# A change to a kernel

A Trainium2 kernel in Tile. Each change is traced through the code before it is run; then its result is given, and at the end why.

## The inputs

From the reference program:

~~~python
D_MODEL = 1024
BATCH = 1
SEQ = 512
DEPTH = 2
ROPE_THETA = 500000.0
EPS = 1e-6
NEG = -1e30
Q_BLOCK = 128
GROUP_WIDTH = D_MODEL // 4
D_MIX = 4 * GROUP_WIDTH
MLA_HEADS = 4
MLA_NOPE = 64
MLA_ROPE = 32
MLA_QK = MLA_NOPE + MLA_ROPE
MLA_V = GROUP_WIDTH // MLA_HEADS
MLA_Q_RANK = 256
MLA_KV_RANK = 128
CONV_WIDTH = 3
SG_CHUNK = 128
SG_GROUPS = 4
SG_GDIM = GROUP_WIDTH // SG_GROUPS
MOBA_HEADS = 4
MOBA_HD = GROUP_WIDTH // MOBA_HEADS
MOBA_ROT = MOBA_HD // 4
MOBA_BLOCK = 256
MOBA_TOPK = 3
SPLIT_SIZES = (
    MLA_Q_RANK, MLA_KV_RANK, MLA_ROPE, GROUP_WIDTH,
    GROUP_WIDTH, GROUP_WIDTH, GROUP_WIDTH, GROUP_WIDTH,
    GROUP_WIDTH, GROUP_WIDTH, GROUP_WIDTH,
    GROUP_WIDTH, GROUP_WIDTH, GROUP_WIDTH, GROUP_WIDTH,
)
D_IN = 3488
kernel_name = "hybrid_parallel_mla_conv_sgmlp_moba"
_drawn_inputs = setup_inputs
def setup_inputs(seed: int = 0) -> dict:
    key = jax.random.key(seed)
    ks = jax.random.split(key, 24)
    L, D, GW = DEPTH, D_MODEL, GROUP_WIDTH
    f32 = jnp.float32
    def nrm(k, shape, scale):
        return jax.random.normal(k, shape, f32) * scale
    def gain(k, shape):
        return 1.0 + 0.05 * jax.random.normal(k, shape, f32)
    x = jax.random.normal(ks[0], (BATCH, SEQ, D), f32)
    offset = jax.random.randint(ks[1], (BATCH, 1), 0, 4096, dtype=jnp.int32)
    positions = (offset + jnp.arange(SEQ, dtype=jnp.int32)[None, :]).astype(jnp.int32)
    return {
        "x": x,
        "positions": positions,
        "norm_g": gain(ks[2], (L, D)),
        "w_in": nrm(ks[3], (L, D, D_IN), D ** -0.5),
        "mla_q_norm_g": gain(ks[4], (L, MLA_Q_RANK)),
        "mla_w_uq": nrm(ks[5], (L, MLA_Q_RANK, MLA_HEADS * MLA_QK), MLA_Q_RANK ** -0.5),
        "mla_kv_norm_g": gain(ks[6], (L, MLA_KV_RANK)),
        "mla_w_ukv": nrm(ks[7], (L, MLA_KV_RANK, MLA_HEADS * (MLA_NOPE + MLA_V)), MLA_KV_RANK ** -0.5),
        "mla_q_g": gain(ks[8], (L, MLA_QK)),
        "mla_k_nope_g": gain(ks[9], (L, MLA_NOPE)),
        "mla_k_rope_g": gain(ks[10], (L, MLA_ROPE)),
        "conv_w": nrm(ks[11], (L, CONV_WIDTH, GW), CONV_WIDTH ** -0.5),
        "sg_ln_g": gain(ks[12], (L, GW)),
        "sg_ln_b": nrm(ks[13], (L, GW), 0.02),
        "sg_w": nrm(ks[14], (L, SG_GROUPS, SG_CHUNK, SG_CHUNK), SG_CHUNK ** -0.5),
        "sg_b": 1.0 + nrm(ks[15], (L, SG_GROUPS, SG_CHUNK), 0.1),
        "moba_q_g": gain(ks[16], (L, MOBA_HD)),
        "moba_k_g": gain(ks[17], (L, MOBA_HD)),
        "w_out": nrm(ks[18], (L, D_MIX, D), D_MIX ** -0.5),
    }
def setup_inputs(seed=0):
    import zlib
    import numpy as np
    out = dict(_drawn_inputs(seed))
    spreads = {}
    factors = {'mla_q_norm_g': 8.0,
     'mla_kv_norm_g': 8.0,
     'mla_q_g': 8.0,
     'mla_k_nope_g': 8.0,
     'mla_k_rope_g': 8.0,
     'sg_ln_g': 4.139,
     'sg_ln_b': 8.0,
     'moba_q_g': 8.0,
     'moba_k_g': 8.0}
    for name, (base, spread) in spreads.items():
        noise = np.random.default_rng([zlib.crc32(name.encode()), seed]).standard_normal(out[name].shape)
        drawn = base * np.exp(spread * noise) if base else spread * noise
        out[name] = __import__('jax').numpy.asarray(drawn.astype(out[name].dtype))
    for name, factor in factors.items():
        out[name] = (out[name] * factor).astype(out[name].dtype)
    return out
~~~

## The kernel

This version passes the check below. Parts that the changes do not touch are left out, as marked.

~~~python
from contextlib import ExitStack
import heapq
import math
import concourse.bass as bass
import concourse.tile as tile
from concourse import mybir
from concourse.masks import make_identity
from concourse._compat import with_exitstack
F32 = mybir.dt.float32
F32R = mybir.dt.float32r
I32 = mybir.dt.int32
AF = mybir.ActivationFunctionType
ALU = mybir.AluOpType
AX = mybir.AxisListType
P = 128
S = 512
NT = S // P
D = 1024
KT = D // P
DEPTH = 2
D_IN = 3488
GW = 256
EPS = 1e-6
BIG = 1e30
THETA = 500000.0
TWO_PI = 6.283185307179586
NRAW, NW, NT2 = 2, 6, 11
WSLACK = 300.0
AHEAD, URGENT, VSLACK = 4, 2, 300.0
NWARM, FILL, FILLEND = 5, 0.9, 15000.0
MIXT, MIXLAG, ROWT, COLT = 44000.0, 2000.0, 36000.0, 17500.0
KSPLIT, HMEAN = 6, 0.0
PAIRS = {}
LOPRIO = -5
ROPEB, ROPES = 400.0, 1500.0
EARLY = ('sq0', 'sq1', 'sq2')
YORDER, YCUT = (2, 3, 0, 1, 4, 6, 5, 7), 6
WORDER = (1, 0, 2, 3)
SEVEN = (0, 1)
STOK = (1,)
SPROD = ("p11", "p21", "p3", "p4", "p2", "p1", "p22")
SSUMS = {"p3": 0, "p2": 1, "p1": 2, "p22": 0}
SEQ1 = ['p11', 'ga0', 'p21', 'p3', 'p4', 'p2', 'ga1', 'p1', 'ch0', 'p22', 'cc0', 'gd0', 'cb0', 'su0', 'gd1', 'gb0', 'ch1', 'cc1', 'cb1', 'su1', 'gc0', 'gb1', 'gc1']
K0, K1, KK = (2, 3, 0, 1), (4, 5, 6, 7), (0, 2, 3, 1)
ZPROD = ("b11", "t3", "b21", "t4", "t2", "t1", "b22")
TS0 = 62000.0
SGLOAD = 'p4'
TAIL = ((0, 256), (256, 512))
C_CQ, C_KV, C_GA, C_CH, C_CB, C_CC, C_GB = 0, 256, 416, 672, 928, 1184, 1440
C_SU, C_SV, C_GC, C_MQ, C_MK, C_MV, C_GD = 1696, 1952, 2208, 2464, 2720, 2976, 3232
def dram(ap, offset, pattern):
    return bass.AP(tensor=ap.tensor, offset=ap.offset + offset, ap=pattern)
def split_const(v, bits):
    e = math.floor(math.log2(abs(v))) + 1
    q = 2.0 ** (e - bits)
    a = round(v / q) * q
    return a, v - a
class Event:
    def __init__(self):
        self.t, self.waiters = None, []
class Order:
    def __init__(self):
        self.now = 0.0
        self.clk = {"A": 0.0, "V": 0.0, "G": 0.0, "D": 0.0}
        self.heap, self.seq = [], 0
        self.pe_end, self.fill_until, self.fill = 0.0, 0.0, None
    def spawn(self, gen, due=None, prio=0):
        heapq.heappush(self.heap, (self.now if due is None else due, prio, self.seq, gen))
        self.seq += 1
    def set(self, ev, t):
        ev.t = t
        for prio, gen in ev.waiters:
            self.spawn(gen, self.now, prio)
        ev.waiters = []
    def resume(self, prio, gen):
        try:
            w = next(gen)
        except StopIteration:
            return
        if isinstance(w, Event):
            if w.t is None:
                w.waiters.append((prio, gen))
            else:
                self.spawn(gen, self.now, prio)
        else:
            self.spawn(gen, w, prio)
    def run(self):
        while self.heap:
            due = [x for x in self.heap if x[0] <= self.now]
            if not due:
                self.now = self.heap[0][0]
                continue
            x = min(due, key=lambda y: (y[1], y[0], y[2]))
            self.heap.remove(x)
            heapq.heapify(self.heap)
            self.resume(x[1], x[3])
class Slots:
    def __init__(self, order, n, make):
        self.o, self.make, self.free = order, make, [0.0] * n
        self.ev = []
    def get(self, ch, *a):
        if self.free:
            self.free.sort()
            t = self.free.pop(0)
        else:
            e = Event()
            self.ev.append(e)
            yield e
            t = e.slot
        ch.t = max(ch.t, t)
        return self.make(*a)
    def put(self, ch):
        if self.ev:
            e = self.ev.pop(0)
            e.slot = ch.t
            self.o.set(e, self.o.now)
        else:
            self.free.append(ch.t)
LAT, PELAT, SLACK, PEMARGIN = 130.0, 220.0, 300.0, 80.0
def run_now(gen):
    try:
        next(gen)
    except StopIteration as e:
        return [e.value]
def free_size(ap):
    n = 1
    for d in ap.shape[1:]:
        n *= d
    return n
class Chain:
    def __init__(self, o, t=None):
        self.o = o
        self.t = o.now if t is None else t
        self.pe_t = None
        self.slack, self.lazy = SLACK, False
    def _emit(self, e, cost, f, a, k):
        while max(self.t, self.o.clk[e] if self.lazy else 0.0) > self.o.now + self.slack:
            yield max(self.t, self.o.clk[e] if self.lazy else 0.0) - self.slack
        self.o.clk[e] = max(self.o.clk[e], self.t, self.o.now) + cost
        self.t = self.o.clk[e] + LAT
        f(*a, **k)
    def act(self, f, *a, **k):
        extra = sum(1 for x in ("accum_out", "scale", "bias") if x in k and not isinstance(k[x], float))
        return self._emit("A", 93 + 0.834 * free_size(a[1]) + 93 * extra, f, a, k)
    def dve(self, f, *a, **k):
        src = k["in0"] if "in0" in k else a[1]
        ptr = 61 if "scalar" in k and not isinstance(k["scalar"], float) else 0
        return self._emit("V", 68 + ptr + 1.047 * free_size(src), f, a, k)
    def dve_fast(self, f, *a, **k):
        return self._emit("V", 130 + 0.525 * free_size(a[0]), f, a, k)
    def pool(self, f, *a, **k):
        return self._emit("G", 290 + 2.0 * free_size(a[0]), f, a, k)
    def pow(self, f, *a, **k):
        return self._emit("G", 400 + 165 * free_size(a[0]), f, a, k)
    def pe(self, cost, f, *a, **k):
        if self.t != self.pe_t:
            while self.t + PEMARGIN > self.o.now:
                yield self.t + PEMARGIN
        if self.o.now < self.o.fill_until:
            for _ in range(int((self.o.now - self.o.pe_end) * FILL / (700.0 if self.o.now < 9000.0 else 220.0))):
                self.o.fill()
        self.o.now += cost
        self.o.pe_end = self.o.now
        self.t = self.pe_t = self.o.now + PELAT
        f(*a, **k)
    def wait(self, ev):
        while ev.t is None:
            yield ev
        self.t = max(self.t, ev.t)
def cost(n):
    return max(n / 2.4, 107.0) + 2.0
@with_exitstack
def hybrid_trunk(ctx: ExitStack, tc: tile.TileContext, x, positions, norm_g, w_c, w_f, w_t, w_o, mla_q_norm_g,
# ... lines 174 to 176 left out
    V, A, G, PE = nc.vector, nc.scalar, nc.gpsimd, nc.tensor
    cst = ctx.enter_context(tc.tile_pool(name="cst", bufs=1))
    lay = ctx.enter_context(tc.tile_pool(name="lay", bufs=1))
    big = ctx.enter_context(tc.tile_pool(name="big", bufs=1))
    rawp = ctx.enter_context(tc.tile_pool(name="rawp", bufs=NRAW))
    wsp = ctx.enter_context(tc.tile_pool(name="wsp", bufs=NW))
    t2p = ctx.enter_context(tc.tile_pool(name="t2p", bufs=NT2))
    wk = ctx.enter_context(tc.tile_pool(name="wk", bufs=1))
    v4p = ctx.enter_context(tc.tile_pool(name="v4p", bufs=4))
    tkp = ctx.enter_context(tc.tile_pool(name="tkp", bufs=2))
    pp = ctx.enter_context(tc.tile_pool(name="pp", bufs=1))
    sm = ctx.enter_context(tc.tile_pool(name="sm", bufs=8))
    ps = ctx.enter_context(tc.tile_pool(name="ps", bufs=1, space=bass.MemoryType.PSUM))
    dr = ctx.enter_context(tc.tile_pool(name="dr", bufs=1, space=bass.MemoryType.DRAM))
    ctx.enter_context(tc.manual_schedule())
    o = Order()
    def psum_slots(tag, n):
        return Slots(o, n, lambda name: ps.tile([P, S], F32, tag=tag, bufs=n, name=name))
    accS, trS, sS = psum_slots("acc", 3), psum_slots("tr", 2), psum_slots("s", 3)
    t2S = Slots(o, NT2, lambda name, dt=F32: t2p.tile([P, S], dt, tag="t2", name=name))
    v4S = Slots(o, 4, lambda name, shape, dt: v4p.tile(shape, dt, tag="v4", name=name))
    ydS = Slots(o, 2, lambda name, shape, dt: big.tile(shape, dt, tag="yd", bufs=2, name=name))
    tkS = Slots(o, 2, lambda name, d: tkp.tile([P, NT, 4, d], F32, tag="tk", name=name))
    hS = Slots(o, 2, lambda name: wk.tile([P, D], F32, tag="h", bufs=2, name=name))
    yaS = Slots(o, 1, lambda name: wk.tile([P, S], F32, tag="ya", name=name))
    obS = Slots(o, 1, lambda name: wk.tile([P, S], F32, tag="ob", name=name))
    zzS = Slots(o, 1, lambda name, dt=F32: wk.tile([P, S + 2], dt, tag="zz", name=name))
    def p_slots(tag, n, dt):
        return Slots(o, 1, lambda name: pp.tile([P, n], dt, tag=tag, name=name))
# ... lines 206 to 208 left out
    H_BUF = {"21": (pS[3], obS), "22": (phS[0], plS[0]), "11": (yaS, zzS), "12": (t2S, t2S)}
    rawS = Slots(o, NRAW, lambda name: rawp.tile([P, 1024], F32, tag="raw", name=f"raw_{name}"))
    wS = Slots(o, NW, lambda name: (wsp.tile([P, 1024], F32R, tag="whi", name=f"whi_{name}"),
                                    wsp.tile([P, 1024], F32R, tag="wlo", name=f"wlo_{name}")))
    def split2(ch, hi, lo, src):
        yield from ch.act(A.activation, hi, src, AF.Copy)
        yield from ch.dve(V.tensor_tensor, lo, src, hi.bitcast(F32), op=ALU.subtract)
    def split_scaled(ch, hi, lo, src, g):
        if o.clk["V"] + 600.0 < o.clk["A"]:
            yield from ch.dve(V.tensor_scalar, hi, src, g, None, op0=ALU.mult)
        else:
            yield from ch.act(A.activation, hi, src, AF.Copy, scale=g)
        yield from ch.dve(V.scalar_tensor_tensor, lo, in0=src, scalar=g, in1=hi.bitcast(F32),
                          op0=ALU.mult, op1=ALU.subtract)
    def mm3(ch, n, dst, sh, sl, mh, ml, first, last, go_on=False, low=None):
        c = cost(n)
        k = dict(skip_group_check=True) if go_on else {}
        yield from ch.pe(c, PE.matmul, dst, sh, mh, start=first, stop=False, **k)
        yield from ch.pe(c, PE.matmul, dst, sh, ml, start=False, stop=False, **k)
        if low is not None:
            yield from ch.wait(low)
        yield from ch.pe(c, PE.matmul, dst, sl, mh, start=False, stop=last, **k)
    def dma(ch, nbytes, dst, src):
        o.clk["D"] = max(o.clk["D"], ch.t) + nbytes / 360.0
        nc.sync.dma_start(dst, src)
        ch.t = o.clk["D"] + 2000.0
    x1d = dr.tile([S, D], F32, name="x1d")
    class Unit:
        def __init__(self, src, a, b, name):
            self.src, self.a, self.b, self.name = src, a, b, name
            self.loaded, self.ready, self.wanted = Event(), Event(), False
            self.half, self.high, self.landed = ([Event(), Event()] for _ in range(3))
            self.slots = eS if name[:-2] in EARLY else wS
        def view(self):
            n = self.a * self.b
            return (self.hi[:, :n].rearrange("p (a b) -> p a b", a=self.a),
                    self.lo[:, :n].rearrange("p (a b) -> p a b", a=self.a))
    LATE = {"gc1_0": 2500.0, "ch1_0": 2500.0, "p220_1": 3000.0}
    units, order = {}, []
    early = []
    def early_make(name):
        i = early.pop(0)
        return tuple(y[:, 2 * i:2 * i + 2, :].rearrange("p k n -> p (k n)") for y in (yTh, yTl))
    eS = Slots(o, 0, early_make)
    def early_put(ch):
        early[:] = [0, 1, 2]
        for _ in range(3):
            eS.put(ch)
    def add_unit(*a):
        u = Unit(*a)
        units[u.name] = u
        u.idx = len(order)
        order.append(u)
    tsum = {(l, n): dr.tile([2, P, 1024], F32, name=f"{n}_{l}") for l in SEVEN for n in ("t1", "t2", "t3", "t4")}
    tsum_ev = {(l, n, j): Event() for l, n in tsum for j in range(2)}
    krd = {l: dr.tile([2, 32, S], F32, name=f"krd_{l}") for l in range(DEPTH)}
    ysc = {l: dr.tile([KT, P, S], F32, name=f"ysc_{l}") for l in SEVEN}
    def quad(l, n, j):
        return w_o[l, int(n[2]) - 1, (K0 if n[1] == "1" else K1)[2 * j] // 2]
    def z_src(l, n, j):
        return tsum[l, n][j] if n in ("t1", "t2", "t3", "t4") else quad(l, n, j)
    psum_w = {(l, n): dr.tile([2, P, 1024], F32, name=f"{n}_{l}") for l in STOK for n in ("p1", "p2", "p3", "p4")}
    tsum_ev.update({(l, n, j): Event() for l, n in psum_w for j in range(2)})
    def p_src(l, n, j):
        return psum_w[l, n][j] if len(n) == 2 else w_t[l, int(n[2]) - 1, 2 * int(n[1]) - 2 + j]
# ... lines 274 to 292 left out
    FEATS = ["ga0", "ga1", "ch0", "ch1", "cb0", "cb1", "cc0", "cc1", "gb0", "gb1", "su0", "su1",
             "gc0", "gc1", "gd0", "gd1"]
    TOKS = {"sq": ("sv", "mq"), "kv": ("mk", "mv")}
    SEQ = ["sq", "ga0", "ga1", "kv", "su0", "gc0", "ch0", "cc0", "gd0", "gd1",
# ... lines 297 to 392 left out
                o.spawn(low_half(u, i, c2, lo, raw, hi, g), None, LOPRIO if u.idx < 4 else 5)
                ch.t = max(ch.t, c2.t - LAT)
    def low_half(u, i, ch, lo, raw, hi, g):
        while o.clk["V"] > o.now + VSLACK and u.idx > at[0] + URGENT:
            yield o.now + 100.0
        ch.t = max(ch.t, o.now)
        if g is None:
            yield from ch.dve(V.tensor_tensor, lo, raw, hi.bitcast(F32), op=ALU.subtract)
        else:
            yield from ch.dve(V.scalar_tensor_tensor, lo, in0=raw, scalar=g, in1=hi.bitcast(F32),
                              op0=ALU.mult, op1=ALU.subtract)
        o.set(u.half[i], ch.t)
        if u.half[1 - i].t is not None:
            ch.t = max(ch.t, u.half[1 - i].t)
            u.raw_slots.put(ch)
            o.set(u.ready, ch.t)
    def unit(ch, name, half=None):
        u = units[name]
        at[0] = max(at[0], u.idx)
        for v in order[u.idx:u.idx + AHEAD]:
            v.wanted = True
        yield from ch.wait(u.ready if half is None else u.half[half])
        return u.view()
    LOAD_HOOKS = {}
    at = [0]
    def shared(slots, n):
        left = [n]
        def put(ch):
            left[0] -= 1
            if left[0] == 0:
                slots.put(ch)
        return put
    nhalf = cst.tile([P, 4], F32, name="nhalf")
    G.memset(nhalf, -0.5)
    ident = cst.tile([P, P], F32, name="ident")
    make_identity(nc, ident)
    maskb = cst.tile([P, S], F32, name="maskb")
    cosT = cst.tile([P, NT, 16], F32, name="cosT")
    sinT = cst.tile([P, NT, 16], F32, name="sinT")
    yTh = big.tile([P, KT - 2, S], F32R, name="yTh")
    yTl = big.tile([P, KT - 2, S], F32R, name="yTl")
    G.memset(maskb, 0.0)
    G.affine_select(out=maskb[:, 384:512], in_=maskb[:, 384:512], pattern=[[-1, P]], base=0,
                    channel_multiplier=1, compare_op=ALU.is_ge, fill=BIG)
    junk = cst.tile([P, GW], F32, name="junk")
    pg = cst.tile([P, NT + KT], F32, name="pg")
    posf, gcol = pg[:, 0:NT], pg[:, NT:]
    inv = cst.tile([P, 16], F32, name="inv")
    prow = run_now(t2S.get(Chain(o), "prow"))
    prows = prow[0][:, P:3 * P]
    nc.scalar.dma_start(junk[0:KT, 0:P], dram(norm_g, 0, [[P, KT], [1, P]]))
    nc.scalar.dma_start(prows[:, 0:P].bitcast(I32), dram(positions, 0, [[0, P // NT], [P, NT], [1, P]]))
    for i in range(16):
        G.memset(inv[:, i:i + 1], THETA ** (-i * 2.0 / 32))
    G.tensor_copy(prows[:, P:2 * P], prows[:, 0:P].bitcast(I32))
    one_box = run_now(zzS.get(Chain(o), "ones", F32R))
    coef = one_box[0][:, 256:272].bitcast(F32).rearrange("p (f i) -> p f i", f=2)
    zz_put = shared(zzS, 2)
    for i in range(8):
        G.memset(coef[:, 0, i:i + 1], (-1.0) ** (8 - i) / math.factorial(16 - 2 * i))
        if i < 7:
            G.memset(coef[:, 1, i:i + 1], (-1.0) ** (7 - i) / math.factorial(15 - 2 * i))
    rope_ev = Event()
    def rope_tables():
        ch = Chain(o)
        sc = yield from t2S.get(ch, "rope_scratch")
        def carve(i):
            return sc[:, i * 64:(i + 1) * 64].rearrange("p (t i) -> p t i", t=NT)
        ang, z, cp, sp = (carve(i) for i in range(4))
        kk = [carve(4 + i) for i in range(3)]
        tmp = carve(7)
        both = sc[:, 2 * 64:4 * 64].rearrange("p (f x) -> p f x", f=2)
        zz2 = sc[:, 64:2 * 64].unsqueeze(1).to_broadcast([P, 2, 64])
        ch.slack = ROPES
        def ready():
            while max(o.clk["G"], ch.t) > o.now + ROPES:
                yield max(o.clk["G"], ch.t) - ROPES
        def dv(f, *a, **k):
            yield from ready()
            yield from ch.pool(getattr(G, f), *a, **k)
        def stt(out, in0, c, in1, op0, op1):
            yield from dv("tensor_scalar", tmp, in0, c, None, op0=op0)
            yield from dv("tensor_tensor", out, tmp, in1, op=op1)
        for t in range(NT):
            yield from dv("tensor_scalar", ang[:, t, :], inv, posf[:, t:t + 1], None, op0=ALU.mult)
        magic = 12582912.0
        r1, r2 = [], []
        for k, m in zip(kk, (2.0 ** 22, 2.0 ** 11, 1.0)):
            c = TWO_PI * m
            ca, cr = split_const(c, 13)
            cb, cc = split_const(cr, 13)
            yield from dv("tensor_scalar", k, ang, 1.0 / c, magic, op0=ALU.mult, op1=ALU.add)
            yield from dv("tensor_scalar", k, k, magic, None, op0=ALU.subtract)
            yield from stt(ang, k, -ca, ang, ALU.mult, ALU.add)
            r1.append((k, cb))
            r2.append((k, cc))
        for k, c in r1 + r2:
            yield from stt(ang, k, -c, ang, ALU.mult, ALU.add)
        yield from dv("tensor_scalar", ang, ang, 0.5, None, op0=ALU.mult)
        yield from dv("tensor_tensor", z, ang, ang, op=ALU.mult)
        yield from dv("tensor_tensor", both, coef[:, :, 0:1].to_broadcast([P, 2, 64]), zz2, op=ALU.mult)
        for i in range(1, 8):
            n = 2 if i < 7 else 1
            yield from dv("tensor_tensor", both[:, 0:n, :], both[:, 0:n, :],
                          coef[:, 0:n, i:i + 1].to_broadcast([P, n, 64]), op=ALU.add)
            yield from dv("tensor_tensor", both[:, 0:n, :], both[:, 0:n, :], zz2[:, 0:n, :], op=ALU.mult)
# ... lines 499 to 506 left out
    pcol = cst.tile([P, 14], F32, name="pcol")
    pc_ev = Event()
    def load_rows():
        pr = prow[0]
        nc.gpsimd.dma_start(pr[0:4, 0:P], dram(mla_q_norm_g, 0, [[P, 4], [1, P]]))
        nc.gpsimd.dma_start(pr[4:6, 0:P], dram(mla_kv_norm_g, 0, [[P, 2], [1, P]]))
        for i, g, w in ((6, mla_q_g, 96), (10, mla_k_nope_g, 64)):
            nc.gpsimd.dma_start(pr[i:i + 2, 0:P].rearrange("r (h d) -> r h d", h=2), dram(g, 0, [[w, 2], [0, 2], [1, 64]]))
        for i, g in ((8, moba_q_g), (12, moba_k_g)):
            nc.gpsimd.dma_start(pr[i:i + 2, 0:P].rearrange("r (h d) -> r h d", h=2)[:, :, 16:64],
                              dram(g, 16, [[64, 2], [0, 2], [1, 48]]))
    def param_cols():
        ch = Chain(o, COLT)
        tp = yield from trS.get(ch, "pcT")
        yield from ch.pe(109.0, PE.transpose, tp[:, 0:14], prow[0][0:14, 0:P], ident[0:14, 0:14])
        t2S.put(ch)
        yield from ch.dve(V.tensor_copy, pcol, tp[:, 0:14])
        trS.put(ch)
        for i, f in ((6, -(96 ** -0.5)), (8, -0.125)):
            yield from ch.dve(V.scalar_tensor_tensor, pcol[:, i:i + 2], in0=pcol[:, i:i + 2], scalar=f,
                              in1=pcol[:, i + 4:i + 6], op0=ALU.mult, op1=ALU.mult)
        o.set(pc_ev, ch.t)
    def bcast(src, offset, n, name, q):
        tl = lay.tile([P, n], F32, tag=name, name=name)
        q.dma_start(tl, dram(src, offset, [[0, P], [1, n]]))
        return tl
    class Layer:
        def last(self, n, ch):
            self.got[n].append(ch.t)
            ch.t = max(self.got[n])
            return len(self.got[n]) < NT
    def load_norm_gain(L):
        ch = Chain(o)
        L.ng = []
        for c in (0, 512):
            g = yield from t2S.get(ch, f"ng{c}_{L.l}")
            dma(ch, P * 2048, g, dram(norm_g, L.l * D + c, [[0, P], [1, 512]]))
            L.ng.append(g)
        o.set(L.ng_ev, ch.t)
    def load_params(L, part=None):
        l = L.l
        q = nc.gpsimd if l else nc.sync
        if l:
            o.clk["G"] = max(o.clk["G"], o.now) + 10000.0
        if part in (None, 0):
            L.ssq = lay.tile([P, NT, 3], F32, tag="ssq", name="ssq")
            L.e2 = lay.tile([P, NT, 2], F32, tag="e2", name="e2")
            L.krt = lay.tile([P, NT, 32], F32, tag="krt", name="krt")
            L.rs = {n: lay.tile([P, NT, 4], F32, tag=f"rs_{n}", name=f"rs_{n}") for n in ("q", "k", "mq", "mk")}
            L.gr = bcast(mla_k_rope_g, l * 32, 32, "gr_b", q)
            L.gq = bcast(mla_q_g, l * 96 + 64, 32, "gq_b", q)
        if part in (None, 1):
            L.lg = bcast(sg_ln_g, l * GW, GW, "lg_b", q)
            L.lb = bcast(sg_ln_b, l * GW, GW, "lb_b", q)
            L.dg = {"mq": bcast(moba_q_g, l * 64, 16, "dq_b", q), "mk": bcast(moba_k_g, l * 64, 16, "dk_b", q)}
            L.sgb = lay.tile([P, 4], F32, tag="sgb", name="sgb")
            q.dma_start(L.sgb, dram(sg_b, l * 512, [[1, P], [P, 4]]))
            L.cw = lay.tile([P, 2, 3], F32, tag="cw", name="cw")
            for j in range(3):
                q.dma_start(L.cw[:, :, j], dram(conv_w, (l * 3 + j) * GW, [[1, P], [P, 2]]))
    layers = []
    for l in range(DEPTH):
        L = Layer()
# ... lines 570 to 572 left out
        if l:
            L.xss = [cst.tile([P, 4], F32, name=f"xss{t}_{l}") for t in range(NT)]
# ... lines 575 to 606 left out
    def pow_rstd(ch, dst, src, n):
        return ch.pow(G.tensor_tensor, dst, src, nhalf[:, :n], op=ALU.pow)
    xk, xk_ev, xk_tr = {}, [Event() for _ in range(KT)], [Event() for _ in range(KT)]
    xhi, xlo = ([Event() for _ in range(KT)] for _ in range(2))
    xsum = cst.tile([P, NT, KT // 2], F32, name="xsum")
    xv = cst.tile([P, 4, NT], F32, name="xv")
    xr2 = cst.tile([P, 2, NT], F32R, name="xr2")
    v_ev, r_ev, rh_ev = Event(), Event(), Event()
    rh_box, rh_put = [], shared(hS, 14)
    RV, RR, RE, REE = range(4)
    def rv(i, t):
        return xv[:, i, t:t + 1]
    later = []
    def load_xk(k0, k1):
        ch = Chain(o)
        c0 = (k0 % 2) * P
        src = x[0, :, k0 * P:k1 * P].rearrange("(t p) c -> p t c", p=P)
        dst = xk[k0 // 2][:, :, c0:c0 + (k1 - k0) * P]
        if k0 == 2:
            later.append((dst[:, :, P:2 * P], src[:, :, P:2 * P]))
            dst, src = dst[:, :, 0:P], src[:, :, 0:P]
        dma(ch, P * NT * P * 4 * (k1 - k0), dst, src)
        for k in range(k0, k1):
            o.set(xk_ev[k], ch.t)
    def x_transpose(k):
        ch = Chain(o)
        tp = yield from trS.get(ch, f"xT{k}")
        yield from ch.wait(xk_ev[k])
        for t in range(NT):
            yield from ch.pe(109.0, PE.transpose, tp[:, t * P:(t + 1) * P],
                             xk[k // 2][:, t, (k % 2) * P:(k % 2 + 1) * P], ident)
        o.set(xk_tr[k], ch.t)
        o.spawn(x_parts(k, tp, ch.t), None, -8)
    def by_halves(dst, src, func, scale):
        for i in range(2):
            sl = slice(i * S // 2, (i + 1) * S // 2)
            A.activation(dst[:, sl], src[:, sl], func, scale=scale)
    def x_parts(k, tp, t0):
        L, ch = layers[0], Chain(o, t0)
        if k // 4 not in L.h:
            L.h[k // 4] = [big.tile([P, 4, S], F32R, tag=f"h{x}{k // 4}", name=f"hT{x}{k // 4}_0") for x in "hl"]
        hi, lo = hk(L, k)
        g = gcol[:, k:k + 1]
        yield from ch.act(by_halves if k == 0 else A.activation, hi, tp, AF.Copy, scale=g)
        o.set(xhi[k], ch.t)
        yield from ch.dve(V.scalar_tensor_tensor, lo, in0=tp, scalar=g, in1=hi.bitcast(F32),
                          op0=ALU.mult, op1=ALU.subtract)
        o.set(xlo[k], ch.t)
        trS.put(ch)
# ... lines 656 to 696 left out
    def square_half(ch, L, t, c, junk, xx):
        yield from ch.act(A.activation, junk, xx[:, c * 512:(c + 1) * 512], AF.Square, scale=D ** -0.5,
                          accum_out=L.xss[t][:, c:c + 1])
    def pre_norm(L, t, xx, t0, release):
# ... lines 701 to 717 left out
        def half(c):
# ... lines 719 to 726 left out
            if c not in L.h:
                L.h[c] = [big.tile([P, 4, S], F32R, tag=f"h{x}{c}", name=f"hT{x}{c}_{L.l}") for x in "hl"]
# ... lines 729 to 742 left out
    def p_sum(L, n):
        g = SSUMS[n]
        return [y[:, 2 * g:2 * g + 2, :].rearrange("p a (b n) -> p (a b) n", b=2) for y in (yTh, yTl)]
    def h_copy(ch, L, i, quadrant, tp):
        slots = H_BUF[quadrant][i]
        z = (yield from slots.get(ch, f"a{quadrant}{i}"))[:, 0:512]
        z = z.bitcast(F32)
        yield from ch.act(A.activation, z, tp, AF.Copy)
        L.f32[quadrant, i] = (z, slots)
        o.set(L.q_ev[quadrant, i], ch.t)
# ... lines 753 to 768 left out
    def sum_split(L, n, i, src, slots, t0):
        ch = Chain(o, t0)
        if n == "p22":
            yield from ch.wait(L.p3_done)
        else:
            yield from ch.wait(layers[L.l - 1].out_done)
        while n not in L.want and max(o.clk["A"], o.clk["V"]) > o.now + WSLACK:
            yield o.now + 100.0
        ch.t = max(ch.t, o.now)
        yield from split2(ch, *(z[:, :, i * P:(i + 1) * P] for z in p_sum(L, n)), src.rearrange("p (k n) -> p k n", k=4))
        slots.put(ch)
        o.set(L.ps[n][i], ch.t)
    def hk(L, k):
        hi, lo = L.h[k // 4]
        return hi[:, k % 4, :], lo[:, k % 4, :]
# ... lines 784 to 810 left out
    def head_rstd(ch, L, n, eps):
        r = L.rs[n]
        if isinstance(eps, float):
            yield from ch.dve(V.tensor_scalar, r, r, 1.0, eps, op0=ALU.mult, op1=ALU.add)
        else:
            yield from ch.dve(V.tensor_tensor, r, r, eps.unsqueeze(2).to_broadcast([P, NT, 4]), op=ALU.add)
        r2 = r.rearrange("p t h -> p (t h)")
        yield from ch.pow(G.tensor_tensor, r2, r2, nhalf[:, 0:1].to_broadcast([P, 4 * NT]), op=ALU.pow)
        o.set(L.rs_ev[n], ch.t)
    def key_scale(ch, L, n, K):
        w = K.shape[3]
        for i in range(2):
            k = K[:, 2 * i:2 * i + 2]
            yield from ch.dve(V.tensor_tensor, k, k, L.rs[n][:, 2 * i:2 * i + 2, :].unsqueeze(3).to_broadcast([P, 2, 4, w]),
                              op=ALU.mult)
    def low_stats(L, t, a, t0, done):
# ... lines 827 to 831 left out
        m = sm.tile([P, 8], F32, tag="ms", name=f"ms{t}_{L.l}")
# ... lines 833 to 898 left out
    def q_chain(L, t, q_ps, t0):
# ... lines 900 to 908 left out
        Q = L.Q
# ... lines 910 to 925 left out
    def kv_chain(L, t, kv_ps, t0):
# ... lines 927 to 929 left out
        K = L.K
# ... lines 931 to 956 left out
    def sv_chain(L, t, a, t0, put):
# ... lines 958 to 965 left out
        st = sm.tile([P, 6], F32, tag="bst", name=f"bst{t}_{l}")
        mv = sm.tile([P, 3], F32, tag="bmv", name=f"bmv{t}_{l}")
# ... lines 968 to 1038 left out
    def y_tiles(L, kt):
        hi, lo = (yTh, yTl) if kt < 6 else L.yD
        return hi[:, kt % 6, :], lo[:, kt % 6, :]
# ... lines 1042 to 1088 left out
    def from_acc(ch, L, z, a, square):
        if L.l:
            yield from ch.act(A.activation, z, a, AF.Copy)
        else:
            yield from ch.wait(rh_ev)
            yield from ch.dve(V.tensor_tensor, z, a, rh_box[0][:, S:2 * S] if square else rh_box[0][:, 0:S], op=ALU.mult)
            rh_put(ch)
        accS.put(ch)
# ... lines 1097 to 1114 left out
    def finish(ch, L, kt, yv, tg):
        yield from ch.dve(V.scalar_tensor_tensor, yv, in0=yv, scalar=0.5 if L.l else 1.0, in1=tg, op0=ALU.mult, op1=ALU.mult)
        t2S.put(ch)
        yield from put_y(ch, L, kt, yv)
    def gc_chain(j):
        def f(L, a, t0):
            ch = Chain(o, t0)
            tg = yield from gate(ch, a, f"gc{j}_{L.l}")
            yield from ch.wait(L.u_ev[j])
            yield from finish(ch, L, 4 + j, L.u[j], tg)
            if not (L.seven and j == 1):
                t2S.put(ch)
        return f
    def ch_chain(j):
        def f(L, a, t0):
            ch = Chain(o, t0)
            L.b[j] = yield from t2S.get(ch, f"chs{j}_{L.l}")
            yield from from_acc(ch, L, L.b[j], a, True)
            o.set(L.b_ev[j][0], ch.t)
        return f
# ... lines 1135 to 1154 left out
    def cb_chain(j):
        def f(L, a, t0):
            ch = Chain(o, t0)
            yield from ch.wait(L.b_ev[j][1])
            yield from ch.dve(V.scalar_tensor_tensor, L.b[j], in0=a, scalar=1.0 if L.l else 2.0, in1=L.b[j],
                              op0=ALU.mult, op1=ALU.mult)
            accS.put(ch)
            o.set(L.b_ev[j][2], ch.t)
        return f
    def gb_chain(j):
        def f(L, a, t0):
            ch = Chain(o, t0)
            tg = yield from gate(ch, a, f"gb{j}_{L.l}")
            yield from ch.wait(L.b_ev[j][2])
            yield from finish(ch, L, 2 + j, L.b[j], tg)
            t2S.put(ch)
        return f
    def g_chain(name):
        def f(L, a, t0):
            ch = Chain(o, t0)
            L.gates[name] = yield from gate(ch, a, f"{name}_{L.l}")
            o.set(L.gate_ev[name], ch.t)
        return f
# ... lines 1178 to 1228 left out
    def soft_chain(H, qt, s, t0):
# ... lines 1230 to 1232 left out
        if H.mn is None:
            H.mn = sm.tile([P, 3, NT], F32, tag="mn", bufs=4, name=f"mn{H.name}")
# ... lines 1235 to 1253 left out
    def pt_all(H):
        for kb in range(NT):
            ch = Chain(o)
            yield from pt_block(ch, H, kb)
# ... lines 1258 to 1270 left out
    def pt_split(ch, H, kb, tp, n):
        ph = yield from phS[kb].get(ch, f"ph{H.name}{kb}")
        pl = yield from plS[kb].get(ch, f"pl{H.name}{kb}")
        yield from split2(ch, ph, pl, tp[:, :n])
        trS.put(ch)
        H.pt[kb] = (ph, pl)
        o.set(H.pt_ev[kb], ch.t)
# ... lines 1278 to 1314 left out
    def tsplit(ch, parts, tp):
        for hi, lo, src in parts(tp):
            yield from split2(ch, hi, lo, src)
    def heads(L, grp, Vt, prep, qk):
        prev = None
        ya_box, ya_left, ya_ev = None, None, None
        for h in range(4):
            H = Head()
# ... lines 1323 to 1388 left out
            def free(ch):
                for _ in range(4):
                    t2S.put(ch)
# ... lines 1392 to 1400 left out
        def qk(ch, H, qt, s):
            (qh, ql), (kh, kl) = H.op[0], pair[H.h % 2]
            n = (qt + 1) * P
            yield from mm3(ch, n, s, qh[:96, qt * P:n], ql[:96, qt * P:n], kh[:96, :n], kl[:96, :n], True, True)
# ... lines 1405 to 1417 left out
                def part(kind):
                    ch = Chain(o)
                    tp = yield from trS.get(ch, f"t{kind}{H.name}")
                    for t in range(NT):
                        yield from ch.pe(109.0, PE.transpose, tp[:, t * P:(t + 1) * P],
                                         L.MD[kind][:, t, 2 * hp:2 * hp + 2, :].rearrange("p h d -> p (h d)"),
                                         ident)
                    if hp == 1:
                        ydS.put(ch)
                    for x in range(2):
                        a0, b0 = x * 64, 64 - x * 64
                        a1, b1 = a0 + 64, b0 + 64
                        if kind == "mk":
                            kl = pair["kl", x] = yield from t2S.get(ch, f"kl{x}{H.name}", F32R)
                            yield from Chain(o, ch.t).pool(G.memset, kl[b0:b1, :].bitcast(F32), 0.0)
                        w = yield from t2S.get(ch, f"{kind}{x}{H.name}", F32R)
                        pair[kind, x] = w
                        src = tp[a0:a1, :]
                        if kind == "mq":
                            yield from split2(ch, w[a0:a1, :], w[b0:b1, :], src)
                        else:
                            g = pcol[a0:a1, 8 + L.l:9 + L.l]
                            yield from split_scaled(ch, w[a0:a1, :], kl[a0:a1, :], src, g)
                            yield from ch.act(A.activation, w[b0:b1, :], src, AF.Copy, scale=g)
                        o.set(pair["ev", x][0 if kind == "mq" else 1], ch.t)
                    trS.put(ch)
# ... lines 1444 to 1446 left out
            def free(ch):
                for _ in range(3):
                    t2S.put(ch)
# ... lines 1450 to 1452 left out
        def qk(ch, H, qt, s):
            n = (qt + 1) * P
            qs, kd, kl = (pair[k, H.h % 2] for k in ("mq", "mk", "kl"))
            yield from ch.pe(cost(n), PE.matmul, s, qs[:, qt * P:n], kd[:, :n], start=True, stop=False)
            yield from ch.pe(cost(n), PE.matmul, s, qs[:, qt * P:n], kl[:, :n], start=False, stop=True)
        yield from heads(L, "d", L.Mt, prep, qk)
    def load_x(L, src, t, name, evs=None):
        ch = Chain(o)
        L.x[t] = yield from v4S.get(ch, name, [P, D], F32)
        dma(ch, P * D * 4, L.x[t], src[t * P:(t + 1) * P, :])
        o.set((evs or L.xr)[t], ch.t)
    def load_residual(L):
        for t in (2, 3, 0, 1) if L.seven else range(NT):
            yield from load_x(L, x[0] if L.l == 0 else x1d, t, f"xr{t}_{L.l}")
# ... lines 1467 to 1480 left out
            def release(c):
                c2 = Chain(o, max(c.t, tend))
                v4S.put(c2)
            o.spawn(pre_norm(layers[l + 1], t, L.x[t], ch.t, release))
    def next_params(L):
        ch = Chain(o)
        yield from ch.wait(L.b_ev[1][1])
        for n in ((L.l, "t4", 1), (L.l + 1, "p4", 1)):
            yield from ch.wait(tsum_ev[n])
        load_params(layers[L.l + 1])
# ... lines 1491 to 1503 left out
        def release(c):
            v4S.put(Chain(o, max(c.t, tend)))
# ... lines 1506 to 1524 left out
                    junk_ = yield from trS.get(ch, f"jk{t}{half}")
                else:
                    junk_ = a
                yield from row_done(L, t, half, ch.t, junk_)
                if n in ("t1", "t2") and L.l < DEPTH - 1:
                    trS.put(ch)
        o.set(ev, ch.t)
        if n == "t4":
            o.set(L.s4[i], ch.t)
        if put:
            put(ch)
    def main():
        m = Chain(o)
        def tok(L, n, width, t, dst, k0=0, k1=KT):
            for k in range(k0, k1):
                low = L.hT[t][k // 4] if n == "c" and k % 4 == 0 else None
                if low is not None:
                    yield from m.wait(L.hTh[t][k // 4])
                wh, wlo = yield from unit(m, f"{n}{k // 2}_{L.l}", k % 2)
                hh, hl = hk(L, k)
                yield from mm3(m, width, dst, hh[:, t * P:(t + 1) * P], hl[:, t * P:(t + 1) * P],
                               wh[:, k % 2, :], wlo[:, k % 2, :], k == 0, k == KT - 1, low=low)
                if t == (L.torder[-1] if n == "c" else NT - 1) and k % 2 == 1:
                    done_unit(f"{n}{k // 2}_{L.l}")
                yield o.now
        def c_first(L):
            home = [accS, accS, accS, sS]
            a, us = [], {}
            for t in range(NT):
                a.append((yield from home[t].get(m, f"cq{t}_0")))
            def part(k, t, i):
                (hh, hl), (wh, wl) = hk(L, k), us[k]
                sl = slice(t * P, (t + 1) * P)
                yield from m.pe(cost(416), PE.matmul, a[t][:, 0:416], (hl if i == 2 else hh)[:, sl],
                                wl if i == 1 else wh, start=k == 0 and i == 0, stop=k == KT - 1 and i == 2)
            def ready(k, i):
                u = units[f"c{k // 2}_0"]
                for v in order[u.idx:u.idx + AHEAD]:
                    v.wanted = True
                yield from m.wait((xhi[k], u.half[k % 2], xlo[k])[i])
                if i == 0:
                    yield from m.wait(u.high[k % 2])
                    us[k] = [z[:, k % 2, :] for z in u.view()]
            yield from x_transpose(0)
            for k in range(KSPLIT):
                for i in range(3):
                    yield from ready(k, i)
                    for t in range(NT):
                        yield from part(k, t, i)
                    if i == 0 or i == 1 and k + 1 == KSPLIT:
                        yield from x_transpose(k + 1 + i)
                    if k == 0 and i == 0:
                        o.pos_cols()
                    yield o.now
                if k % 2 == 1:
                    done_unit(f"c{k // 2}_0")
            for t, k in ((0, 6), (1, 6), (0, 7), (1, 7), (2, 6), (2, 7), (3, 6), (3, 7)):
                for i in range(3):
                    if t == 0:
                        yield from ready(k, i)
                    yield from part(k, t, i)
                yield o.now
                if k == KT - 1:
                    o.spawn(low_chain(L, t, a[t], o.now + PELAT, home[t]))
            for k in range(KSPLIT // 2, KT // 2):
                done_unit(f"c{k}_0")
        def done_unit(name):
            if units[name].slots is not eS:
                units[name].slots.put(m)
        def product(L, n, st):
            l = L.l
            bank = st["bank"]
            L.want.update(SPROD[:SPROD.index(n) + 2])
            for i in range(2):
                b = {"p11": "z", "p21": "z", "p3": "x", "p4": "x"}.get(n, "y") + str(i)
                ev = st["ev"][n, i] = Event()
                if n in ("p11", "p3", "p2"):
                    bank[b] = yield from (sS if n == "p11" else accS).get(m, f"p{b}_{l}")
                else:
                    yield from m.wait(st["ev"][{"p21": "p11", "p4": "p3", "p1": "p2", "p22": "p1"}[n], i])
                a = bank[b]
                if n in SSUMS:
                    yield from m.wait(L.ps[n][i])
                for x, kk in enumerate(range(4)):
                    wh, wlo = yield from unit(m, f"{n}{kk // 2}_{l}", kk % 2)
                    if n in SSUMS:
                        hh, hl = (z[:, kk, i * P:(i + 1) * P] for z in p_sum(L, n))
                    else:
                        t = i + (2 if n == "p4" else 0)
                        hh, hl = (z[:, t * P:(t + 1) * P] for z in hk(L, kk + (0 if n == "p11" else 4)))
                    first = n in ("p11", "p3", "p2")
                    yield from mm3(m, 512, a, hh, hl, wh[:, kk % 2, :], wlo[:, kk % 2, :], first and x == 0, x == 3,
                                   not first)
                    if i == 1 and x % 2 == 1:
                        done_unit(f"{n}{kk // 2}_{l}")
                    yield o.now
                o.spawn(p_out(L, n, i, a, st, o.now + PELAT, ev))
            if n == "p3":
                o.set(L.p3_done, o.now)
            if n == SGLOAD:
                o.set(L.sg_go, o.now)
            if n == "p2":
                o.set(L.mix_go, o.now)
# ... lines 1628 to 1661 left out
        def users(L, n, t, a, t0, slots):
            put = shared(slots, 2)
            for i, nm in enumerate(TOKS[n]):
                o.spawn(fns[nm](L, t, a[:, i * 256:(i + 1) * 256], t0, put))
        def seven(L):
            l = L.l
            L.sums = [big.tile([P, 4, 512], F32R, tag=f"h{x}0", name=f"sum{x}_{l}") for x in "hl"]
# ... lines 1669 to 1671 left out
            def left(n, kk, i):
                c = i * P
                if n in ("t2", "t1"):
                    z, ev = [y[:, kk, (256 if n == "t2" else 0):] for y in L.sums], L.s[n][kk]
                else:
                    kt = (K0 if n in ("b11", "t3", "b22") else K1)[kk]
                    z = [y[:, (256 if n in ("t3", "t4") else 0):] for y in y_tiles(L, kt)]
                    ev = L.s[n][kk] if n == "b22" else L.y[kt]
                return z[0][:, c:c + P], z[1][:, c:c + P], ev
            def prod(n, i, a, first, c0=0, c1=512):
                for x, kk in enumerate(KK):
                    wh, wlo = yield from unit(m, f"{n}{kk // 2}_{l}", kk % 2)
                    yh, yl, ev = left(n, kk, i)
                    yield from m.wait(ev)
                    yield from mm3(m, c1 - c0, a[:, c0:c1], yh, yl, wh[:, kk % 2, c0:c1], wlo[:, kk % 2, c0:c1],
                                   first and x == 0, x == 3, not first)
                    if i == 1 and c1 == 512 and x >= 2:
                        done_unit(f"{n}{kk // 2}_{l}")
                    yield o.now
            def minus(i, src, dst, t0, ev):
                ch = Chain(o, t0)
                yield from ch.act(A.activation, dst, src, AF.Copy, scale=-1.0)
                o.set(ev, ch.t)
# ... lines 1695 to 1796 left out
                def part(t, a, i0, i1, c0=0, c1=512):
                    for i in range(i0, i1):
                        k = YORDER[i]
                        yield from m.wait(L.y[k])
                        if k // 2 not in us:
                            us[k // 2] = yield from unit(m, f"wo{half}{k // 2}_{l}")
                        wh, wlo = us[k // 2]
                        yh, yl = y_tiles(L, k)
                        yield from mm3(m, c1 - c0, a[:, c0:c1], yh[:, t * P:(t + 1) * P], yl[:, t * P:(t + 1) * P],
                                       wh[:, k % 2, c0:c1], wlo[:, k % 2, c0:c1], i == 0, i == KT - 1)
                        if t == NT - 1 and c1 == 512 and all(x // 2 != k // 2 for x in YORDER[i + 1:]):
                            done_unit(f"wo{half}{k // 2}_{l}")
                        yield o.now
                acc = {}
                for group, cut in (((0, 1, 2), YCUT), ((3,), 0)) if half == 0 else (((t,), 0) for t in range(NT)):
                    for i0, i1 in ((0, cut), (cut, KT)):
                        for t in group:
                            if i0 == i1:
                                continue
                            if i0 == 0:
                                acc[t] = yield from accS.get(m, f"o{half}{t}_{l}")
                            if (l, half, t) == (DEPTH - 1, 1, NT - 1):
                                for c0, c1 in TAIL:
                                    yield from part(t, acc[t], i0, i1, c0, c1)
                                    o.spawn(out_chain(L, half, t, acc[t], o.now + PELAT, c0, c1))
                                    if c1 < 512:
                                        acc[t] = yield from accS.get(m, f"o{half}{t}{c1}_{l}")
                                continue
                            yield from part(t, acc[t], i0, i1)
                            if i1 == KT:
                                o.spawn(out_chain(L, half, t, acc[t], o.now + PELAT))
                    if half == 0 and group[0] == 0 and l + 1 < DEPTH:
                        o.spawn(load_norm_gain(layers[l + 1]))
                        load_params(layers[l + 1])
            o.set(L.out_done, o.now)
            if l + 1 == DEPTH or l + 1 not in STOK:
                early_put(m)
            ydS.put(m)
            ydS.put(m)
    L0 = layers[0]
    def start():
        o.clk["D"] = 1000.0
        cw = Chain(o)
        for kp in range(KT // 2):
            xk[kp] = yield from v4S.get(cw, f"x{kp}_0", [P, NT, 2 * P], F32)
        load_xk(0, 1)
        wp = yield from sS.get(cw, "warm")
        ones = one_box[0][:, 0:P].bitcast(F32)
        V.memset(ones, 1.0)
        V.tensor_copy(one_box[0][:, P:2 * P], ones)
        A.activation(xsum[:, 0, 0:1], ones[:, 0:1], AF.Square, scale=D ** -0.5)
        o.fill = lambda: PE.matmul(wp[:, 0:P], ones, ones, start=True, stop=True)
        for _ in range(NWARM):
            o.fill()
        PE.transpose(wp[:, 256:256 + KT], junk[0:KT, 0:P], ident[0:KT, 0:KT])
        V.tensor_copy(gcol, wp[:, 256:256 + KT])
        def pos_cols():
            PE.transpose(wp[:, 384:512], prows[:, P:2 * P], ident)
            def take():
                V.tensor_copy(posf, wp[:, 384:384 + NT])
                return
                yield
            o.spawn(take(), 6200.0, -9)
        o.pos_cols = pos_cols
        o.pe_end, o.fill_until = 3700.0, FILLEND
        o.clk["V"] = 3700.0
        def fill_end():
            o.fill_until = 0.0
            sS.put(Chain(o))
            return
            yield
        o.spawn(fill_end(), FILLEND, -9)
        LOAD_HOOKS["c0_0"] = (lambda: load_xk(2, 4),)
        LOAD_HOOKS["c1_0"] = (lambda: load_xk(4, 6),)
        LOAD_HOOKS["c2_0"] = (lambda: load_xk(6, 8),)
        G.memset(prow[0][0:14, 0:P], 1.0)
        load_rows()
        o.clk["G"] = 10000.0
        LOAD_HOOKS["sq1_0"] = (lambda: load_params(L0, 0),)
        LOAD_HOOKS["sq3_0"] = (lambda: load_params(L0, 1),)
        o.spawn(param_cols(), COLT, 2)
        for u in order[:10]:
            u.wanted = True
        o.spawn(load_units(), None, 4)
        o.spawn(split_units(0, 4), None, LOPRIO)
        o.spawn(split_units(4, len(order)), None, 5)
        o.spawn(rope_tables(), 3700.0, 4)
        o.spawn(x_stats(), None, 5)
        o.spawn(x_row(), ROWT, 5)
        o.spawn(main(), None, 10)
    o.spawn(t_sums((0, z_src, "t", "b"), *((l, p_src, "p", "p") for l in STOK)), TS0, 4)
    o.spawn(start())
    o.run()
def _lay_out(inputs):
    import numpy as np
    d = dict(inputs)
    w_in, w_out = d.pop("w_in"), d.pop("w_out")
    d["w_c"] = w_in[:, :, :416].reshape(DEPTH, 4, 2, P, 416).transpose(0, 1, 3, 2, 4)
    f = np.concatenate([w_in[:, :, C_GA:C_SV], w_in[:, :, C_GC:C_MQ], w_in[:, :, C_GD:D_IN]], axis=2)
    d["w_f"] = f.reshape(DEPTH, KT, P, 16, P).transpose(0, 3, 2, 1, 4)
    t = np.stack([np.concatenate([w_in[:, :, C_SV:C_GC], w_in[:, :, C_MQ:C_MK]], axis=2), w_in[:, :, C_MK:C_GD]], axis=1)
    d["w_t"] = t.reshape(DEPTH, 2, 4, 2, P, 512).transpose(0, 1, 2, 4, 3, 5)
    d["w_o"] = w_out.reshape(DEPTH, 4, 2, P, 2, 512).transpose(0, 4, 1, 3, 2, 5)
    d["mla_w_uq"] = d["mla_w_uq"].reshape(DEPTH, 2, P, 384).transpose(0, 2, 1, 3)
    d["sg_w"] = d["sg_w"].transpose(0, 3, 1, 2)
    flat = {"w_c": 832, "w_f": 1024, "w_t": 1024, "w_o": 1024, "mla_w_uq": 768}
    for n, c in flat.items():
        a = np.ascontiguousarray(d[n])
        d[n] = a.reshape(a.shape[:a.ndim - 2] + (c,))
    return d
_INS = ['x', 'positions', 'norm_g', 'w_c', 'w_f', 'w_t', 'w_o', 'mla_q_norm_g', 'mla_w_uq', 'mla_kv_norm_g',
        'mla_w_ukv', 'mla_q_g', 'mla_k_nope_g', 'mla_k_rope_g', 'conv_w', 'sg_ln_g', 'sg_ln_b', 'sg_w', 'sg_b',
        'moba_q_g', 'moba_k_g']
_OUTS = [((1, 512, 1024), 'float32')]
def kernel(**inputs):
    import numpy as _np
    import concourse.bacc as _bacc
    import concourse.tile as _tile
    from concourse import mybir as _mybir
    from concourse.bass_utils import run_bass_kernel_spmd as _run
    nc = _bacc.Bacc("TRN2", target_bir_lowering=False, num_devices=1)
    inputs = _lay_out(inputs)
    arrays, args = {}, []
    for name in _INS:
        a = _np.ascontiguousarray(inputs[name])
        arrays[f"in_{name}_dram"] = a
        args.append(nc.dram_tensor(f"in_{name}_dram", a.shape, _mybir.dt.from_np(a.dtype), kind="ExternalInput").ap())
    for i, (shape, dtype) in enumerate(_OUTS):
        dt = _mybir.dt.from_np(_np.dtype(dtype))
        args.append(nc.dram_tensor(f"out_{i}_dram", shape, dt, kind="ExternalOutput").ap())
# ... lines 1927 to 1932 left out
~~~

## The check

Each version is built for the chip and then run in the instruction-level simulator with its race detector on. The run must end, and the outputs must be finite and agree with the reference within bounds. A version can fail by a data race, a semaphore race, a deadlock, NaN or inf, wrong values, a read of memory that it has not written, or a refusal by the build. The simulator fills memory that was never written with NaN and refuses most reads of bytes that still belong to an earlier tile. Tile gives a tile its slot at its first write; tiles of one tag take their slots in the order in which the code first writes them, while other ready work may be reordered; a deadlock over slots is found when the kernel is built.

## Change 1, to the kernel above

~~~diff
--- before.py
+++ after.py
@@ -44,6 +44,7 @@
 K0, K1, KK = (2, 3, 0, 1), (4, 5, 6, 7), (0, 2, 3, 1)
 ZPROD = ("b11", "t3", "b21", "t4", "t2", "t1", "b22")
 TS0 = 62000.0
+POST = 6200.0
 SGLOAD = 'p4'
 TAIL = ((0, 256), (256, 512))
 C_CQ, C_KV, C_GA, C_CH, C_CB, C_CC, C_GB = 0, 256, 416, 672, 928, 1184, 1440
@@ -441,10 +442,8 @@
     prow = run_now(t2S.get(Chain(o), "prow"))
     prows = prow[0][:, P:3 * P]
     nc.scalar.dma_start(junk[0:KT, 0:P], dram(norm_g, 0, [[P, KT], [1, P]]))
-    nc.scalar.dma_start(prows[:, 0:P].bitcast(I32), dram(positions, 0, [[0, P // NT], [P, NT], [1, P]]))
     for i in range(16):
         G.memset(inv[:, i:i + 1], THETA ** (-i * 2.0 / 32))
-    G.tensor_copy(prows[:, P:2 * P], prows[:, 0:P].bitcast(I32))
     one_box = run_now(zzS.get(Chain(o), "ones", F32R))
     coef = one_box[0][:, 256:272].bitcast(F32).rearrange("p (f i) -> p f i", f=2)
     zz_put = shared(zzS, 2)
@@ -1573,7 +1572,7 @@
                         yield from part(k, t, i)
                     if i == 0 or i == 1 and k + 1 == KSPLIT:
                         yield from x_transpose(k + 1 + i)
-                    if k == 0 and i == 0:
+                    if k == 0 and i == 2:
                         o.pos_cols()
                     yield o.now
                 if k % 2 == 1:
@@ -1845,6 +1844,7 @@
         V.memset(ones, 1.0)
         V.tensor_copy(one_box[0][:, P:2 * P], ones)
         A.activation(xsum[:, 0, 0:1], ones[:, 0:1], AF.Square, scale=D ** -0.5)
+        nc.scalar.dma_start(prows[:, 0:P].bitcast(I32), dram(positions, 0, [[0, P // NT], [P, NT], [1, P]]))
         o.fill = lambda: PE.matmul(wp[:, 0:P], ones, ones, start=True, stop=True)
         for _ in range(NWARM):
             o.fill()
@@ -1856,7 +1856,7 @@
                 V.tensor_copy(posf, wp[:, 384:384 + NT])
                 return
                 yield
-            o.spawn(take(), 6200.0, -9)
+            o.spawn(take(), POST, -9)
         o.pos_cols = pos_cols
         o.pe_end, o.fill_until = 3700.0, FILLEND
         o.clk["V"] = 3700.0
@@ -1871,6 +1871,7 @@
         LOAD_HOOKS["c2_0"] = (lambda: load_xk(6, 8),)
         G.memset(prow[0][0:14, 0:P], 1.0)
         load_rows()
+        G.tensor_copy(prows[:, P:2 * P], prows[:, 0:P].bitcast(I32))
         o.clk["G"] = 10000.0
         LOAD_HOOKS["sq1_0"] = (lambda: load_params(L0, 0),)
         LOAD_HOOKS["sq3_0"] = (lambda: load_params(L0, 1),)
~~~

### Trace

1. Hunks in the diff's order.
 - New constant `POST = 6200.0`.
 - Setup: the scalar-queue DMA of `positions` into `prows[:, 0:P]` and the GpSimd `tensor_copy` into `prows[:, P:2*P]` are removed.
 - `c_first`: `o.pos_cols()` moves from i == 0 to i == 2 at k == 0.
 - `start()`: the same DMA is issued after the Square activation.
 - `take()` is spawned at `POST`, the same number.
 - `start()`: the `tensor_copy` now follows `load_rows()`.
 The buffers are the t2 slot `prow` (columns 128..383), PSUM tile `wp` (tag "s") and `posf`, that is `pg[:, 0:4]`.

2. Who writes `prows` before it is read? In traced order: DMA into columns 128..255, then `G.memset(prow[0][0:14, 0:P], 1.0)`, `load_rows()` into rows 0..13 of columns 0..127, then `G.tensor_copy(prows[:, P:2 * P], prows[:, 0:P].bitcast(I32))`. The DMA is traced in `start()` before the copy, so read-after-write is recorded in that direction. `prow` was obtained by `run_now(t2S.get(...))` at setup, and only `tile()` is called there.

3. First write of the t2 tag: does the slot order change? Before, the first write of `prow` was the DMA at setup. Now it is the DMA in `start()`. Could another t2 tile be written earlier? `o.spawn(t_sums(...), TS0, 4)` is due at 62000, and `o.spawn(start())` is due at 0, so `start()` runs first. Inside it, `v4S.get` with free slots does not yield, and `load_xk` writes v4 tiles only. `rope_tables` is spawned at the end of `start()`. So `prow` is still the first t2 tile written.

4. Does `start()` suspend between its lines? It has `yield from v4S.get` four times over 4 slots, and `sS.get` over 3 slots; `get` yields only when `self.free` is empty. `start()` therefore runs in one piece. All its instructions are traced before `main()` starts.

5. Does the `one_box` tile cross with the moved copy? The copy uses `prows` only; `ones` is columns 0..127 of the zz tile and `coef` columns 256..271. They do not meet.

6. `pos_cols` is called at k == 0, i == 2. It runs `PE.transpose(wp[:, 384:512], prows[:, P:2 * P], ident)`, reading what GpSimd wrote in step 2. The trace order is copy in `start()`, transpose in `main()`. The write region is all 128 partitions by 128 columns: the DMA's pattern `[[0, 32], [4, ...]]` has counts 32, 4, 128, giving 32 x 4 = 128 rows (P // NT = 32), with strides 0, P, 1. All 128 partitions are written.

7. Is `take()` spawned after its due time a fault? `o.spawn(take(), POST, -9)` puts a generator due at 6200; if now is past that, `run` picks it at the next selection since due <= now, with the lowest prio -9. The transpose is issued before the spawn, so `V.tensor_copy(posf, wp[:, 384:384+NT])` always follows it in the trace. `pos_cols` does not itself yield.

8. Is `wp` still held when the later `pos_cols` runs? `fill_end` releases the "s" slot at FILLEND = 15000: `sS.put(Chain(o))`. In `c_first`, `home[3]` is `sS`; three slots serve `wp`, `cq3_0`, and one free. If `pos_cols` came after 15000, `sS` would already count that slot as free. The time at k == 0, i == 2 depends on `xlo[0]`, `u.half`, and the x loads. The first chunk is 256 KiB: o.clk["D"] = 1000 plus 262144/360 = 728 plus 2000 gives about 3.7 us for x chunk 0. Weight c0 is 128 x 832 x 4 bytes, about 1183 more, so near 5 us. Then a transpose, split, 12 matmuls of cost 175 = 2.1 us, and x_transpose(1), also waiting on `xk_ev[1]`. Near 7 to 9 us, well below 15000. No new "s" tile is due by then; the next users come later, from `low_chain`.

9. Is `posf` written before rope reads it? `rope_tables` is spawned at 3700, prio 4, and its first action uses `posf[:, t:t + 1]` in `dv("tensor_scalar", ang[:, t, :], inv, posf[...])`. `ready()` yields while `max(o.clk["G"], ch.t) > o.now + ROPES`; `o.clk["G"] = 10000.0` and ROPES = 1500, so the first emission comes at now >= 8500. In the base version `take()` is due at 6200, safely earlier. Now the call is made only at i == 2. Is that before 8500? `ch.pool` also waits only on `ch.t` and slack. No event ties rope to `posf`.

10. Working the clock: after x_transpose(0) near 3.8 to 4.3 us (four transposes of 109), `xhi[0]` costs two activations, near 4.7 to 5.2. The wait for `high[0]` needs the first half of the c0 load: queued after x chunk 0, 1728 + 592 + 2000 = 4.3 us, then split to about 4.8. Round i == 0 ends near 6.2; x_transpose(1) waits on `xk_ev[1]`, a load whose spawning line is left out; if queued after c0 it lands near 2911 + 728 + 2000 = 5.6, so the transposes end near 6.7. Round i == 1 ends near 7.4, i == 2 near 8.1. The margin to 8500 is about 400 ns, with `high`/`half` splits partly unseen.

11. If missed, `pg` columns 0..3 would be read unwritten. `pos_cols` is called before `yield o.now`, and `take` at prio -9 wins over rope at prio 4. So `take()` at 8.1 lies ahead of 8500 by the estimate.

12. Is the GpSimd copy legal and ordered with `load_rows`? Its DMAs write columns 0..127 only; the copy reads columns 128..255. SBUF to SBUF, int32 to F32, unchanged operands.

13. Forecast: a pass, with the riskiest access being rope's read of `posf`, closed by `o.clk["G"] = 10000.0` against ROPES, on a narrow estimated margin.

Verdict before the run: it passes the check (chance of passing: 75 in 100).

### Result

The version passed the check.

## Why change 1 passed

A near version read memory that it had not written, or went out of bounds:

~~~text
RuntimeError: Attempt to read data for sbuf tensor pg_129 (id: 14) accessed memory that's uninitialized
~~~

From that version to this one:

~~~diff
--- before.py
+++ after.py
@@ -1573,5 +1573,5 @@
                     if i == 0 or i == 1 and k + 1 == KSPLIT:
                         yield from x_transpose(k + 1 + i)
-                    if k == 1 and i == 0:
+                    if k == 0 and i == 2:
                         o.pos_cols()
                     yield o.now
~~~

`rope_tables` reads `posf` in its first instructions and waits on no event for it. What protects the read is emission order: `take()` must emit its copy into `posf` before `rope_tables` emits that read. `o.clk["G"] = 10000.0` with `ROPES` 1500 holds `rope_tables` until `o.now` reaches 8500.

With `if k == 0 and i == 2:` the last yield before `o.pos_cols()` follows the i == 1 round, near 7.4 us by the kernel's own clock (`load_units` is left out). The four matmuls of i == 2 then run without a yield, and `take()` at prio -9 goes first.

With the near version's `if k == 1 and i == 0:`, main passes another round, about 0.7 us, and then `x_transpose(2)`. Its fresh chain yields until `self.t + PEMARGIN`, near 8.9 us, past 8500. `rope_tables` can therefore emit its read there, before `pos_cols` is called. The message, uninitialized data in `pg_129`, fits: `posf` is `pg[:, 0:NT]`. It names the tensor and not the instruction, so the reader is likely the `tensor_scalar` on `inv` and `posf`. The rule, a read such as rope's of `posf` needs an earlier write in emission order, comes from the message and the code.

On a chip. No chip run of this version is shown, and a pass in the simulator leaves that open.

The trace in hindsight. The forecast was right. Steps 9 to 11 decided it: no event ties rope to `posf`, and the last yield before the call must come before 8500.

Step 10, "The margin to 8500 is about 400 ns", is false: that is measured at the end of the i == 2 round, but rope can run only at a yield, the last near 7.4 us, so the margin is about 1.1 us.

Step 6, "`[[0, 32], [4, ...]]`", is false: the pattern is [[0, 32], [128, 4], [1, 128]]; its counts and strides given next are right.

Step 13 credits only the G clock; `k == 0 and i == 2` is the other half, as the near run shows.

Step 10 rested on the left-out load and split lines; the pass settles that doubt for the simulator.

To carry over. When a generator-ordered kernel moves a producer later, find the consumer that reads without waiting on an event, and compare its earliest emission time with the last yield before the producer is emitted.
